# A change to a kernel

A Trainium2 kernel in raw Bass. Each change is traced through the code before it is run; then its result is given, and at the end why.

## The inputs

From the reference program:

~~~python
D_MODEL = 1024
BATCH = 1
SEQ = 512
DEPTH = 1
N_HEADS = 8
HEAD_DIM = 64
ATTN_WIDTH = N_HEADS * HEAD_DIM
IDX_HEADS = 4
IDX_DIM = 64
TOPK_MAX = 256
Q_BLOCK = 128
POOL_WINDOWS = (2, 4, 8, 16)
POOL_GROUPS = 4
POOL_GROUP_DIM = 128
POOL_WIDTH = POOL_GROUPS * POOL_GROUP_DIM
D_FF = 2816
CONV_WIDTH = 3
EPS = 1e-6
N_MOD = 6
IN_SIZES = (ATTN_WIDTH, ATTN_WIDTH, ATTN_WIDTH,
            IDX_HEADS * IDX_DIM, IDX_DIM, IDX_HEADS,
            POOL_WIDTH,
            D_MODEL, D_MODEL)
IN_TOTAL = sum(IN_SIZES)
kernel_name = "hybrid_dsa_pool_convffn_block"
_drawn_inputs = setup_inputs
def setup_inputs(seed: int = 0) -> dict:
    key = jax.random.key(seed)
    ks = jax.random.split(key, 20)
    f = jnp.float32
    D = D_MODEL
    nrm = lambda k, shape, fan: jax.random.normal(k, shape, f) * (fan ** -0.5)
    return {
        "x": jax.random.normal(ks[0], (BATCH, SEQ, D), f),
        "c": jax.random.normal(ks[1], (BATCH, D), f),
        "w_ada": nrm(ks[2], (DEPTH, D, N_MOD * D), D) * 0.5,
        "b_ada": jax.random.normal(ks[3], (DEPTH, N_MOD * D), f) * 0.02,
        "norm1_g": 1.0 + 0.05 * jax.random.normal(ks[4], (DEPTH, D), f),
        "w_in": nrm(ks[5], (DEPTH, D, IN_TOTAL), D),
        "q_norm_g": 1.0 + 0.05 * jax.random.normal(ks[6], (DEPTH, HEAD_DIM), f),
        "k_norm_g": 1.0 + 0.05 * jax.random.normal(ks[7], (DEPTH, HEAD_DIM), f),
        "w_attn_br": nrm(ks[8], (DEPTH, ATTN_WIDTH, D), ATTN_WIDTH),
        "w_pool_grp": nrm(ks[9], (DEPTH, POOL_GROUPS, POOL_GROUP_DIM, POOL_GROUP_DIM), POOL_GROUP_DIM),
        "pool_scale": 1.0 + 0.1 * jax.random.normal(ks[10], (DEPTH, POOL_WIDTH), f),
        "w_pool_br": nrm(ks[11], (DEPTH, POOL_WIDTH, D), POOL_WIDTH),
        "w_out": nrm(ks[12], (DEPTH, D, D), D),
        "norm2_g": 1.0 + 0.05 * jax.random.normal(ks[13], (DEPTH, D), f),
        "w_up": nrm(ks[14], (DEPTH, D, 2 * D_FF), D),
        "conv_w": nrm(ks[15], (DEPTH, CONV_WIDTH, 2 * D_FF), CONV_WIDTH),
        "conv_b": jax.random.normal(ks[16], (DEPTH, 2 * D_FF), f) * 0.02,
        "w_down": nrm(ks[17], (DEPTH, D_FF, D), D_FF),
    }
def setup_inputs(seed=0):
    import zlib
    import numpy as np
    out = dict(_drawn_inputs(seed))
    spreads = {}
    factors = {'norm1_g': 3.005,
     'q_norm_g': 8.0,
     'k_norm_g': 8.0,
     'pool_scale': 3.569,
     'norm2_g': 3.736,
     'conv_b': 8.0}
    for name, (base, spread) in spreads.items():
        noise = np.random.default_rng([zlib.crc32(name.encode()), seed]).standard_normal(out[name].shape)
        drawn = base * np.exp(spread * noise) if base else spread * noise
        out[name] = __import__('jax').numpy.asarray(drawn.astype(out[name].dtype))
    for name, factor in factors.items():
        out[name] = (out[name] * factor).astype(out[name].dtype)
    return out
~~~

## The kernel

This version passes the check below. Parts that the changes do not touch are left out, as marked.

~~~python
from contextlib import ExitStack
import concourse.bass as bass
from concourse import mybir
F32 = mybir.dt.float32
F32R = mybir.dt.float32r
ALU = mybir.AluOpType
ACT = mybir.ActivationFunctionType
AX_X = mybir.AxisListType.X
P = 128
S, D, FF = 512, 1024, 2816
H, HD = 8, 64
IH = 4
TOPK = 128
TAPS = 3
EPS = 1e-6
NT = S // P
KD = D // P
KA = H * HD // P
KF = FF // P
NPAIR = H // 2
WINDOWS = (2, 4, 8, 16)
PAD = 16
# ... lines 23 to 31 left out
NSTAGE = 3
# ... lines 33 to 39 left out
STEPS = NT * H
SLOTS = STEPS + 5
ORDER = (0, 3, 1, 2)
# ... lines 43 to 48 stand in the diff
    if t < STEPS:
        p, n = divmod(t // 2, 4)
        return ("gp" if n < 2 else "pb", 2 * p + n % 2), "low" if t % 2 else "high"
    return {STEPS: (("ga", 0), "high"), STEPS + 1: (("ga", 0), "low"),
            STEPS + 3: (("ga", 1), "high"), STEPS + 4: (("ga", 1), "low")}.get(t)
class Schedule:
    def __init__(self):
        self.items = []
        self.units = []
        self.unit = {}
# ... lines 59 to 79 left out
    def group(self, g):
        self.units.append((1, g))
        self.item_of.append(None)
        self.unit["mg", g] = len(self.units) - 1
        self.opens((("mg", g), "dve"))
    def pair(self, w, kind, m, c0, nk, drain):
        self.load(w, (c0 + m * P,), 0, nk, [(kind, m), (kind, m + 1)])
        self.opens(((kind, m), drain), ((kind, m + 1), drain))
def schedule():
    s = Schedule()
    s.pair("in", "qi", 0, C_QI, KD, "dve")
    s.load("in", (C_KI,), 0, KD, [("kw", 0)])
    s.opens((("kw", 0), "dve"))
    for kind, c0, drain in (("q", C_Q, "dve"), ("k", C_K, "act")):
# ... lines 94 to 101 stand in the diff
        if m % 2 == 0:
            s.items.append(("w", "in", ((C_U if kind == "u" else C_V) + m * P,), 0, KD))
            s.last_use.append(None)
            staged[kind] = len(s.items) - 1
        s.units.append((KD, m % 2))
        s.item_of.append(staged[kind])
        s.unit[kind, m] = len(s.units) - 1
        s.opens(((kind, m), "act"))
        if m % 2:
            s.last_use[staged[kind]] = ("unit", len(s.units))
    for p in range(KD // 2):
        s.pair("in", "gp", 2 * p, C_GP, KD, "act")
# ... lines 114 to 127 left out
        for k0 in range(0, KF, KD):
# ... lines 129 to 133 left out
def build_layer(nc, x, c, w_ada, b_ada, norm1_g, w_in, q_norm_g, k_norm_g, w_attn_br, w_pool_grp, pool_scale,
                w_pool_br, w_out, norm2_g, w_up, conv_w, conv_b, w_down, out):
    sch = schedule()
# ... lines 137 to 151 left out
    with ExitStack() as ctx:
# ... lines 153 to 164 left out
        ident = place("ident", [P, P], F32)
# ... lines 166 to 170 left out
        qgain = place("qgain", [P, 1], F32)
# ... lines 172 to 177 left out
        wi = place("wi", [P, NT * IH], F32)
# ... lines 179 to 184 left out
        hT = place("hT", [P, 2, KD, S], F32R)
# ... lines 186 to 188 left out
        def arena(name, shape, dt, kb):
            return place(name, shape, dt, base + int(kb * K1))
# ... lines 191 to 197 left out
                      for j, n in enumerate((2 * q, 2 * q + 1))] for q in range(KD // 2)]
        qT = arena("qT", [P, 2, KA, S], F32R, 0)
        kT = arena("kT", [P, 2, KA, S], F32R, 16)
# ... lines 201 to 211 stand in the diff
        iscore = arena("iscore", [P, NPAIRS - P], F32, 93)
        work = arena("work", [P, NPAIRS - P], F32, 97.5)
# ... lines 214 to 225 stand in the diff
        araw = arena("araw", [P, S], F32, 101)
        macc = arena("macc", [P, D], F32, 103)
        nrm = arena("nrm", [P, 2, S], F32, 97)
# ... lines 229 to 237 left out
        banks = [ctx.enter_context(nc.psum_tensor(f"bank{n}", [P, S], F32)) for n in range(8)]
        SC, PT, OB = banks[3:5], banks[5:7], banks[7]
# ... lines 240 to 252 left out
        drained = {"act": sem("drained_act"), "dve": sem("drained_dve")}
# ... lines 254 to 285 left out
        part_hi = sem("part_hi")
        wi_t = sem("wi_t")
        wi_row = sem("wi_row")
        wi_ok = sem("wi_ok")
        i_dot = sem("i_dot")
        i_relu = sem("i_relu")
        i_sum = sem("i_sum")
# ... lines 293 to 298 left out
        pad_ok = sem("pad_ok")
# ... lines 300 to 328 left out
        class Progress:
            def __init__(self, eng, step):
                self.eng, self.step, self.n, self.last = eng, step, {}, None
            def did(self, ins, signal=None):
                signal = self.step if signal is None else signal
                self.n[id(signal)] = self.n.get(id(signal), 0) + 1
                ins.then_inc(signal, 1)
                self.last = (signal, self.n[id(signal)])
                return self.last
            def settle(self, mark=None):
                signal, n = mark or self.last
                self.eng.wait_ge(signal, n)
        def bank(name):
            return banks[sch.chunk[name] % NBANK]
        def await_chunk(eng, name):
            eng.wait_ge(used, sch.unit[name] + 1)
        def await_drained(eng, name):
            who, n = drained_count[sch.chunk[name]]
            eng.wait_ge(drained[who], n)
        def await_bank(eng, name):
            if sch.chunk[name] >= NBANK:
                who, n = drained_count[sch.chunk[name] - NBANK]
                eng.wait_ge(drained[who], n)
# ... lines 352 to 373 left out
        def _(sp):
            def load_item(n):
                item = sch.items[n]
                if n >= NSTAGE:
                    kind, count = sch.last_use[n - NSTAGE]
                    sp.wait_ge({"mod": mod_sum, "unit": low}[kind], count)
# ... lines 380 to 385 left out
                _, w, columns, k0, k1 = item
                if len(columns) == 2:
                    for part, c0 in enumerate(columns):
                        sp.dma_start(slot[:, part * WU:(part + 1) * WU].rearrange("p (k n) -> p k n", n=P),
                                     weights[w][:, k0:k1, c0:c0 + P]).then_inc(stage_in[n % NSTAGE], 16)
# ... lines 391 to 393 left out
                sp.dma_start(slot[:, 0:(k1 - k0) * wide].rearrange("p (k n) -> p k n", n=wide),
                             weights[w][:, k0:k1, c0:c0 + wide]).then_inc(stage_in[n % NSTAGE], 16)
# ... lines 396 to 406 left out
            for r, src in ((V_Q, q_norm_g), (V_K, k_norm_g)):
                for half in range(2):
                    sp.dma_start(rows[r:r + 1, 0, half * HD:(half + 1) * HD], src).then_inc(rows_in, 16)
# ... lines 410 to 415 left out
            sp.dma_start(wgrp[:, :, :], w_pool_grp[0].rearrange("g c d -> c g d")).then_inc(wgrp_in, 16)
# ... lines 417 to 428 left out
        def _(pool):
            pool.memset(ident[:, :], 0.0).then_inc(consts, 1)
            pool.memset(cap[:, :], -TAKEN_BELOW).then_inc(consts, 1)
            pool.memset(halves[:, :], 1.0).then_inc(consts, 1)
            pool.memset(ones[:, :], 1.0).then_inc(consts, 1)
            pool.iota(dist[:, :], [[-1, S]], base=(NT - 1) * P, channel_multiplier=1,
                      allow_small_or_imprecise_dtypes=True).then_inc(consts, 1)
            pool.iota(invn[:, :], [[1, PAD]], base=1, channel_multiplier=0,
                      allow_small_or_imprecise_dtypes=True).then_inc(consts, 1)
            pool.wait_ge(consts, 6)
            pool.affine_select(out=ident[:, :], in_=ident[:, :], compare_op=ALU.not_equal, fill=1.0, base=0,
                               pattern=[[-1, P]], channel_multiplier=1).then_inc(consts, 1)
            pool.affine_select(out=cap[:, :], in_=cap[:, :], compare_op=ALU.is_ge, fill=FUTURE, base=0,
                               pattern=[[-1, P]], channel_multiplier=1).then_inc(consts, 1)
            pool.affine_select(out=halves[:, 0:1], in_=halves[:, 0:1], compare_op=ALU.is_gt, fill=0.0, base=HD,
                               pattern=[[0, 1]], channel_multiplier=-1).then_inc(consts, 1)
            pool.affine_select(out=halves[:, 1:2], in_=halves[:, 1:2], compare_op=ALU.is_ge, fill=0.0, base=-HD,
# ... lines 446 to 453 stand in the diff
                    n = summed[0]
                    pool.wait_ge(high, n + 1)
                    if n >= NRING:
                        pool.wait_ge(used, n - NRING + 1)
                    pool.tensor_tensor(unit_split(n, 1), unit_source(n), unit_split(n, 0).bitcast(F32),
                                       ALU.subtract).then_inc(low, 1)
                    summed[0] += 1
# ... lines 461 to 470 stand in the diff
                        pool.wait_ge(w_step, adds[0])
                    dst = wsum[0] if src is not wsum[0] else wsum[1]
                    last = 2 * have == WINDOWS[g]
                    ins = pool.tensor_tensor(dst[:, 2 * have - 1:], src[:, 2 * have - 1:],
                                             src[:, have - 1:PAD + S - have], ALU.add)
                    if last:
                        ins.then_inc(w_ok, 1)
                    else:
                        ins.then_inc(w_step, 1)
                        adds[0] += 1
                    src, have = dst, 2 * have
            def pooled_low(g):
                pool.wait_ge(p_hi, g + 1)
                pool.tensor_tensor(pooled[:, 1, :], pmean[:, :], pooled[:, 0, :].bitcast(F32),
                                   ALU.subtract).then_inc(p_lo, 1)
            def k_low(m):
                pool.wait_ge(k_hi, m + 1)
                pool.tensor_tensor(kT[:, 1, m, :], knorm[:, m % 2, :], kT[:, 0, m, :].bitcast(F32),
# ... lines 489 to 514 stand in the diff
            me = Progress(act, act_step)
            made = [0]
            def high_parts(upto):
                while made[0] < min(upto, len(sch.units)):
# ... lines 519 to 555 left out
            def h_high(which, shift):
                act.wait_ge(mod_ok, shift + (2 if shift == 0 else 1))
                for k in range(KD):
                    act.wait_ge(n_ok, which * KD + k + 1)
                    me.did(act.activation(hT[:, 0, k, :], nrm[:, k % 2, :], ACT.Identity,
                                          bias=mod[:, shift * KD + k:shift * KD + k + 1]), h_hi)
            h_high(0, 0)
            for m in range(2):
                chunk(("qi", m))
                me.did(act.activation(qiT[:, 0, m, :], bank(("qi", m))[:, :], ACT.Copy), part_hi)
            chunk(("kw", 0))
            b = bank(("kw", 0))
# ... lines 568 to 594 stand in the diff
                                      PT[m % 2][:, :].rearrange("p (t h d) -> p t h d", t=NT, h=2), ACT.Copy), v_hi)
            def v_raw(m):
                chunk(("v", m))
                if m >= 2:
                    act.wait_ge(v_t, m - 1)
                me.did(act.activation(vraw[:, m % 2, :], bank(("v", m))[:, :], ACT.Copy), drained["act"])
            def mixed(g):
                name = ("mg", g)
                chunk(name)
                me.did(act.activation(mix[:, 0, g, :], bank(name)[:, :], ACT.Copy,
                                      scale=vec[:, V_POOL + g:V_POOL + g + 1]), part_hi)
# ... lines 606 to 616 left out
            def u_raw(g):
                chunk(("u", g))
                if g >= 2:
                    act.wait_ge(p_ok, g - 1)
                me.did(act.activation(u[g % 2][:, PAD:PAD + S], bank(("u", g))[:, :], ACT.Copy), drained["act"])
            def pooled_high(g):
                act.wait_ge(p_ok, g + 1)
                if g:
                    act.wait_ge(used, sch.unit["mg", g - 1] + 1)
                me.did(act.activation(pooled[:, 0, :], pmean[:, :], ACT.Copy), p_hi)
            u_raw(0)
            act.wait_ge(qk_mean, 1)
# ... lines 629 to 659 stand in the diff
                if t == 0:
                    act.wait_ge(sel_ok, NT - 1)
                if t >= 2:
                    act.wait_ge(exp_ok, t - 1)
                me.did(act.activation(logit[:, t % 2, 0:n], dsel[:, offset(i):offset(i + 1)], ACT.Copy,
                                      scale=alibi[:, i * H + h:i * H + h + 1]), linear)
            alibi_terms(0)
            def gate(n):
# ... lines 668 to 670 left out
                me.did(act.activation(tga[:, n % 2, :], bank(("ga", n))[:, :], ACT.Tanh, scale=0.5), drained["act"])
            for t in range(SLOTS):
# ... lines 673 to 691 left out
                if 2 <= t < STEPS + 2:
                    n = (step_of(t - 2)[1] + 1) * P
                    act.wait_ge(prob_t, t - 1)
                    if t == 2:
                        act.wait_ge(k_lo, KA)
# ... lines 697 to 703 left out
                if t and filler(t - 1) and filler(t - 1)[1] == "low":
                    name = filler(t - 1)[0]
                    chunk(name)
                    if name[0] == "gp":
                        me.did(act.activation(ypool[:, name[1], :], bank(name)[:, :], ACT.Tanh, scale=0.5),
                               drained["act"])
# ... lines 710 to 722 left out
            for m in range(KD):
                chunk(("wo", m))
                await_drained(act, ("wo", m))
# ... lines 726 to 731 left out
            def last_tap(kind, m, y):
                col = m if kind == "ua" else KF + m
                chunk((kind, m))
                me.did(act.activation(y[:, m % 2, :], bank((kind, m))[:, :], ACT.Identity,
                                      bias=conv[:, TAPS * 2 * KF + col:TAPS * 2 * KF + col + 1],
                                      scale=conv[:, (TAPS - 1) * 2 * KF + col:(TAPS - 1) * 2 * KF + col + 1]), y_tap)
# ... lines 738 to 740 left out
            for m in range(KF):
# ... lines 742 to 747 left out
                await_drained(act, ("ua", m))
# ... lines 749 to 760 left out
        def _(dve):
# ... lines 762 to 845 left out
            def low_of(out_ap, full, hi, signal):
                me.did(dve.tensor_tensor(out_ap, full, hi.bitcast(F32), ALU.subtract), signal)
            for m in range(2):
                dve.wait_ge(part_hi, m + 1)
                low_of(qiT[:, 1, m, :], bank(("qi", m))[:, :], qiT[:, 0, m, :], drained["dve"])
            dve.wait_ge(part_hi, 4)
            b = bank(("kw", 0))
            me.did(dve.tensor_tensor(kiT[HD:P, 1, :], b[0:HD, :], kiT[0:HD, 0, :].bitcast(F32), ALU.subtract))
            low_of(kiT[0:HD, 1, :], b[0:HD, :], kiT[0:HD, 0, :], drained["dve"])
            dve.wait_ge(wi_t, 1)
# ... lines 856 to 876 stand in the diff
                    src = work if rounds[0] else iscore
                    me.settle()
                    found = [me.did(dve.max(top8[:, i, :], row_of(src, i))) for i in range(1, NT)]
                    for i in range(1, NT):
                        me.settle(found[i - 1])
# ... lines 882 to 897 stand in the diff
                dve.wait_ge(v_hi, m + 1)
                low_of(vS[:, :, 2 * m:2 * m + 2, 1, :], PT[m % 2][:, :].rearrange("p (t h d) -> p t h d", t=NT, h=2),
                       vS[:, :, 2 * m:2 * m + 2, 0, :], v_lo)
            def mixed(g):
                dve.wait_ge(part_hi, 4 + KA + g + 1)
                me.did(dve.scalar_tensor_tensor(out=mix[:, 1, g, :], in0=bank(("mg", g))[:, :],
                                                scalar=vec[:, V_POOL + g:V_POOL + g + 1], in1=mix[:, 0, g, :].bitcast(F32),
                                                op0=ALU.mult, op1=ALU.subtract), drained["dve"])
            def pool_mean(g):
                window = WINDOWS[g]
                src, own = wsum[g % 2], u[g % 2]
                dve.wait_ge(w_ok, g + 1)
                if g:
                    dve.wait_ge(p_lo, g)
                me.did(dve.scalar_tensor_tensor(out=pmean[:, window - 1:], in0=src[:, PAD + window - 1:],
                                                scalar=1.0 / window, in1=own[:, PAD + window - 1:],
                                                op0=ALU.mult, op1=ALU.subtract))
                me.did(dve.tensor_tensor(pmean[:, 0:window - 1], src[:, PAD:PAD + window - 1], invn[:, 0:window - 1],
                                         ALU.mult))
                me.settle()
                me.did(dve.tensor_tensor(pmean[:, 0:window - 1], pmean[:, 0:window - 1], own[:, PAD:PAD + window - 1],
                                         ALU.subtract), p_ok)
            def k_normed(m):
                dve.wait_ge(kroot_t, m + 1)
                if m >= 2:
                    dve.wait_ge(k_lo, m - 1)
                me.did(dve.scalar_tensor_tensor(out=knorm[:, m % 2, :], in0=kraw[:, m, :], scalar=vec[:, V_K:V_K + 1],
                                                in1=SC[m % 2][:, :], op0=ALU.mult, op1=ALU.mult), kn_ok)
            top_rounds(1)
            dve.wait_ge(qk_root, 1)
            me.did(dve.reciprocal(stat[:, 2, :], stat[:, 1, :]), qk_inv)
            for h in range(H):
                me.did(dve.tensor_scalar(alibi[:, :].rearrange("p (t h) -> p h t", h=H)[:, h, :],
                                         stat[:, 1, :].rearrange("p (t h) -> p h t", h=2 * H)[:, h, :],
# ... lines 932 to 948 stand in the diff
                me.did(dve.tensor_scalar(dsel[:, offset(i):offset(i + 1)], row_of(work, i), TAKEN_BELOW, BIG,
                                         ALU.is_gt, ALU.mult))
            me.settle()
# ... lines 952 to 961 stand in the diff
                if t >= 7 and t % NT == 3:
                    h = t // NT - 1
                    dve.wait_ge(head_lo, h + 1)
                    r = (h % 2) * HD
                    me.did(dve.tensor_tensor(araw[r:r + HD, :], OB[0:HD, :], araw[r:r + HD, :], ALU.add), head_ok)
                if t < STEPS:
# ... lines 968 to 971 left out
                    me.did(dve.tensor_tensor_reduce(logit[:, t % 2, 0:n], logit[:, t % 2, 0:n], SC[t % 2][:, 0:n],
                                                    1.0, TAKEN, ALU.add, ALU.max, smax[:, t:t + 1]), logit_ok)
# ... lines 974 to 992 left out
                if t and filler(t - 1) and filler(t - 1)[1] == "low" and filler(t - 1)[0][0] == "pb":
# ... lines 994 to 996 left out
                    dve.wait_ge(drained["act"], drained_count[sch.chunk["gp", m]][1])
                    me.did(dve.scalar_tensor_tensor(out=ypool[:, m, :], in0=ypool[:, m, :], scalar=1.0,
                                                    in1=bank(name)[:, :], op0=ALU.add, op1=ALU.mult),
                           drained["dve"])
# ... lines 1001 to 1009 left out
            for m in range(KD):
# ... lines 1011 to 1013 left out
                dve.wait_ge(drained["act"], drained_count[sch.chunk["ga", m]][1])
                if m >= 2:
                    dve.wait_ge(m_lo, m - 1)
                me.did(dve.scalar_tensor_tensor(out=msum[:, m % 2, :], in0=tga[:, m % 2, :], scalar=1.0,
                                                in1=bank(("ab", m))[:, :], op0=ALU.add, op1=ALU.mult), drained["dve"])
# ... lines 1019 to 1024 left out
            for m in range(KD):
# ... lines 1026 to 1028 left out
                me.did(dve.scalar_tensor_tensor(out=xT[:, m, :], in0=bank(("wo", m))[:, :],
                                                scalar=mod[:, 2 * KD + m:2 * KD + m + 1], in1=xT[:, m, :],
                                                op0=ALU.mult, op1=ALU.add), drained["dve"])
# ... lines 1032 to 1038 left out
            def first_taps(kind, m, y):
                col = m if kind == "ua" else KF + m
                dve.wait_ge(y_tap, 2 * m + (1 if kind == "ua" else 2))
                for back in (1, 2):
# ... lines 1043 to 1045 left out
                    me.did(dve.scalar_tensor_tensor(out=y[:, m % 2, back:], in0=bank((kind, m))[:, 0:S - back],
                                                    scalar=w, in1=y[:, m % 2, back:], op0=ALU.mult, op1=ALU.add),
                           drained["dve"] if back == 2 else None)
# ... lines 1049 to 1051 left out
            for m in range(KF):
# ... lines 1053 to 1057 left out
                me.settle()
                me.did(dve.tensor_tensor(ya[:, m % 2, :], ya[:, m % 2, :], yb[:, m % 2, :], ALU.mult), g_ok)
            gu_low(KF - 1)
            for m in range(KD):
                await_chunk(dve, ("dn", m))
                me.did(dve.scalar_tensor_tensor(out=xT[:, m, :], in0=bank(("dn", m))[:, :],
                                                scalar=mod[:, 5 * KD + m:5 * KD + m + 1], in1=xT[:, m, :],
# ... lines 1065 to 1074 stand in the diff
            def low_products(n, out_bank, rhs, k0=0, last=True):
                nk = sch.units[n][0]
                lo = unit_split(n, 1)
                pe.wait_ge(low, n + 1)
                for k in range(nk):
                    mm = pe.matmul(out_bank[:, :], lo[:, k, :], rhs[:, 0, k0 + k, :], start=False,
                                   stop=last and k == nk - 1)
                mm.then_inc(used, 1)
            def product(name, rhs):
                await_bank(pe, name)
                high_products(sch.unit[name], bank(name), rhs)
                low_products(sch.unit[name], bank(name), rhs)
            def first_products(names, which):
                for name in names:
                    await_bank(pe, name)
                    pe.wait_ge(high, sch.unit[name] + 1)
                    pe.wait_ge(low, sch.unit[name] + 1)
                for k in range(KD):
# ... lines 1093 to 1098 left out
                    for name in names:
                        mm = pe.matmul(bank(name)[:, :], unit_split(sch.unit[name], 0)[:, k, :], hT[:, 1, k, :],
                                       start=False, stop=k == KD - 1)
                        if k == KD - 1:
                            mm.then_inc(used, 1)
            pe.wait_ge(consts, 11)
            pe.wait_ge(c_in, 16)
            pe.transpose(banks[2][:, 0:KD], crow[:, :], ident[0:KD, 0:KD]).then_inc(c_t, 1)
            pe.wait_ge(x_in, 16 * NT)
            for k in range(KD):
                if k >= 4:
                    pe.wait_ge(x_kept[k % 2], (k - 4) // 2 + 1)
                for t in range(NT):
                    mm = pe.transpose((SC + PT)[k % 4][:, t * P:(t + 1) * P], xn[:, t, k * P:(k + 1) * P],
                                      ident[:, :])
                mm.then_inc(x_t, 1)
            def spread_roots(which):
                pe.wait_ge(diag_ok, NT * (which + 1))
                for t in range(NT):
                    mm = pe.matmul(SC[0][:, t * P:(t + 1) * P], ones[:, :], diag[:, t, :], start=True, stop=True)
                mm.then_inc(root_b, 1)
            def mod_columns(j):
# ... lines 1121 to 1125 left out
                for k in range(KD):
                    mm = pe.matmul((SC[0] if j == 2 else OB)[:, MC + k:MC + k + 1], macc[:, k * P:(k + 1) * P], ones[:, 0:1],
                                   start=True, stop=True)
                mm.then_inc(mod_col, 1)
# ... lines 1130 to 1134 left out
            pe.transpose(OB[:, 2 * P:2 * P + left], rows[0:left, 2, :], ident[0:left, 0:left]).then_inc(rows_t, 1)
            spread_roots(0)
            pe.wait_ge(c_silu, 1)
            for q in range(KD // 2):
                pe.wait_ge(ada_in[q][0], 16)
                for r in range(2):
                    k = 2 * q + r
                    for half in range(2):
                        mm = pe.matmul(banks[half][0:1, :], csil[:, k:k + 1],
                                       ada_first[q][0][:, r, half * S:(half + 1) * S],
                                       start=k == 0, stop=k == KD - 1)
            mm.then_inc(mod_first, 1)
            pe.wait_ge(mod_row, 2)
            for k in range(KD):
                mm = pe.matmul(banks[2][:, k:k + 1], mrow[:, k * P:(k + 1) * P], ones[0:1, 0:1], start=True, stop=True)
            mm.then_inc(mod_turn, 1)
            mod_columns(1)
# ... lines 1152 to 1175 stand in the diff
                    pe.wait_ge(wi_ok, 1)
                for t in range(NT):
                    mm = pe.matmul(OB[:, t * 2 * H + 2 * n:t * 2 * H + 2 * n + 2], sq[:, n % 2, t * P:(t + 1) * P],
# ... lines 1179 to 1189 stand in the diff
                    pe.wait_ge(v_lo, m - 1)
                for t in range(NT):
                    mm = pe.transpose(PT[m % 2][:, t * P:(t + 1) * P], vraw[:, m % 2, t * P:(t + 1) * P], ident[:, :])
                mm.then_inc(v_t, 1)
            def k_turn(m):
                pe.wait_ge(kroot_ok, m + 1)
                if m >= 2:
                    pe.wait_ge(kn_ok, m - 1)
                for t in range(NT):
                    mm = pe.transpose(SC[m % 2][:, t * P:(t + 1) * P], kroot[:, m % 2, t * P:(t + 1) * P], ident[:, :])
                mm.then_inc(kroot_t, 1)
            def group(g):
                pe.wait_ge(p_lo, g + 1)
                product(("mg", g), pooled[:, :, :].rearrange("p a (k n) -> p a k n", k=1))
            product(("u", 0), hT)
# ... lines 1205 to 1227 stand in the diff
                    r = slice((h % 2) * HD, (h % 2 + 1) * HD)
                    if t % (2 * NT) == 0:
                        pe.wait_ge(k_lo, h // 2 + 1)
                    if t < 2:
                        pe.wait_ge(kn_ok, KA)
# ... lines 1233 to 1237 left out
                    for a, b in THREE:
                        mm = pe.matmul(SC[t % 2][:, 0:(i + 1) * P], qT[r, a, h // 2, i * P:(i + 1) * P],
                                       kT[r, b, h // 2, 0:(i + 1) * P], start=(a, b) == (0, 0), stop=a == 1)
                    mm.then_inc(score, 1)
                if 2 <= t < STEPS + 2:
# ... lines 1243 to 1246 left out
                    for j in range(i + 1):
                        mm = pe.transpose(PT[t % 2][:, j * P:(j + 1) * P], prob[:, t % 2, j * P:(j + 1) * P],
                                          ident[:, :])
                    mm.then_inc(prob_t, 1)
                if filler(t):
                    name, part = filler(t)
                    if part == "high":
                        await_bank(pe, name)
                    (high_products if part == "high" else low_products)(
                        sch.unit[name], bank(name), mix if name[0] == "pb" else hT)
                if 3 <= t < STEPS + 3:
# ... lines 1258 to 1261 left out
                    for j in range(i + 1):
                        for part in range(2):
                            mm = pe.matmul(OB[:, i * P:(i + 1) * P], vS[:, j, h, :, :],
                                           pT[:, (t - 1) % 2, part, j * P:(j + 1) * P],
                                           start=j == 0 and part == 0, stop=j == i and part == 1)
                    mm.then_inc(pv_ok, 1)
# ... lines 1268 to 1277 left out
            def token_squares(m):
# ... lines 1279 to 1281 left out
                for t in range(NT):
                    mm = pe.matmul(OB[:, m * NT + t:m * NT + t + 1], sq2[:, m % 2, t * P:(t + 1) * P], ones[:, 0:1],
                                   start=True, stop=True)
                mm.then_inc(x2_sum, 1)
# ... lines 1286 to 1301 left out
            def out_turn(m):
                pe.wait_ge(drained["dve"], drained_count[sch.chunk["dn", m]][1])
                if m >= 2:
                    pe.wait_ge(out_ok, m - 1)
                for t in range(NT):
                    mm = pe.transpose(PT[m % 2][:, t * P:(t + 1) * P], xT[:, m, t * P:(t + 1) * P], ident[:, :])
                mm.then_inc(out_t, 1)
            for m in range(0, KD, 2):
                n = sch.unit["dn", m] - 4
                for k0 in range(0, KF, KD):
                    pe.wait_ge(gu_lo, min(k0 + KD, KF))
                    for half in range(2):
                        if k0 == 0:
                            await_bank(pe, ("dn", m + half))
# ... lines 1316 to 1344 left out
~~~

## The check

Each version is built for the chip and then run in the instruction-level simulator with its race detector on. The run must end, and the outputs must be finite and agree with the reference within bounds. A version can fail by a data race, a semaphore race, a deadlock, NaN or inf, wrong values, a read of memory that it has not written, or a refusal by the build. The simulator fills memory that was never written with NaN and refuses most reads of bytes that still belong to an earlier tile. The race detector takes semaphore waits and drains, with what follows from them, as order. Queue order serves between TensorE's matmuls and transposes, except in the row-tile case below; on another engine it does not order a compute instruction's write after an earlier compute instruction's read, whatever the distance. It also counts as data races, when nothing orders them, two engines on one PSUM bank and 32-partition quadrant, reads included; two matmuls from different row tiles of one tiling mode into one bank and quadrant; and two Pool instructions in which different Q7 cores both read or both write the same 16 partitions, the cores being counted from each operand's start partition. A wait on an engine's compute instruction covers its earlier compute instructions. Most reads of SBUF or PSUM bytes last written under another tensor's name are refused, padding included.

## Change 1, to the kernel above

~~~diff
--- before.py
+++ after.py
@@ -43,6 +43,8 @@
 MC, WC = 480, NT * 2 * H
 MOD2_SLOT = STEPS // 2 + 2
 ROW_LOADS = 11
+def index_steps(n):
+    return range(3 * (n - 1), 3 * n) if 1 <= n <= (NT - 1) * IH // 3 else ()
 def step_of(t):
     return t // NT, ORDER[t % NT]
 def filler(t):
@@ -94,8 +96,8 @@
         for m in range(0, KA, 2):
             s.pair("in", kind, m, c0, KD, drain)
     staged = {}
-    for kind, m in (("u", 0), ("u", 1), ("u", 2), ("mg", 0), ("u", 3), ("mg", 1), ("v", 0), ("mg", 2), ("v", 1),
-                    ("mg", 3), ("v", 2), ("v", 3)):
+    for kind, m in (("u", 0), ("u", 1), ("u", 2), ("u", 3), ("v", 0), ("mg", 0), ("v", 1), ("mg", 1), ("v", 2),
+                    ("mg", 2), ("v", 3), ("mg", 3)):
         if kind == "mg":
             s.group(m)
             continue
@@ -201,11 +203,11 @@
         vS = arena("vS", [P, NT, H, 2, HD], F32R, 32)
         kraw = arena("kraw", [P, KA, S], F32, 48)
         sq = arena("sq", [P, 2, S], F32, 56)
-        dist = arena("dist", [P, S], F32, 60)
-        wgrp = arena("wgrp", [P, KA, P], F32, 62)
+        dist = arena("dist", [P, S], F32, 76)
+        wgrp = arena("wgrp", [P, KA, P], F32, 78)
         qiT = arena("qiT", [P, 2, 2, S], F32R, 64)
         kiT = arena("kiT", [P, 2, S], F32R, 72)
-        vraw = arena("vraw", [P, 2, S], F32, 28)
+        vraw = arena("vraw", [P, 2, S], F32, 93)
         wiT = arena("wiT", [P, S], F32, 84)
         cap = arena("cap", [P, P], F32, 86.5)
         dsel = arena("dsel", [P, NPAIRS], F32, 88)
@@ -214,12 +216,12 @@
         relu = arena("relu", [P, 2, S], F32, 102)
         kroot = arena("kroot", [P, 2, S], F32, 80)
         knorm = arena("knorm", [P, 2, S], F32, 84)
-        u = [arena(f"u{n}", [P, PAD + S], F32, 16 + 2.0625 * n) for n in range(2)]
-        wsum = [arena(f"wsum{n}", [P, PAD + S], F32, 20.125 + 2.0625 * n) for n in range(2)]
-        pmean = arena("pmean", [P, S], F32, 24.25)
+        u = [arena(f"u{n}", [P, PAD + S], F32, 64 + 2.0625 * n) for n in range(2)]
+        wsum = [arena(f"wsum{n}", [P, PAD + S], F32, 68.125 + 2.0625 * n) for n in range(2)]
+        pmean = arena("pmean", [P, S], F32, 72.25)
         pooled = arena("pooled", [P, 2, S], F32R, 103)
-        mix = arena("mix", [P, 2, KA, S], F32R, 64)
-        ypool = arena("ypool", [P, KD, S], F32, 48)
+        mix = arena("mix", [P, 2, KA, S], F32R, 48)
+        ypool = arena("ypool", [P, KD, S], F32, 64)
         pT = arena("pT", [P, 2, 2, S], F32R, 80)
         logit = arena("logit", [P, 2, S], F32, 93)
         prob = arena("prob", [P, 2, S], F32, 97)
@@ -446,8 +448,6 @@
                                pattern=[[0, 1]], channel_multiplier=1).then_inc(consts, 1)
             pool.affine_select(out=dsel[:, 0:P], in_=dist[:, (NT - 1) * P:S], compare_op=ALU.is_ge, fill=BIG, base=0,
                                pattern=[[-1, P]], channel_multiplier=1).then_inc(consts, 1)
-            pool.memset(u[0][:, 0:PAD], 0.0).then_inc(pad_ok, 1)
-            pool.memset(u[1][:, 0:PAD], 0.0).then_inc(pad_ok, 1)
             summed = [0]
             def low_parts(upto):
                 while summed[0] < upto:
@@ -461,10 +461,11 @@
             adds = [0]
             def window_sums(g):
                 pool.wait_ge(drained["act"], drained_count[sch.chunk["u", g]][1])
-                if g == 0:
-                    pool.wait_ge(pad_ok, 2)
-                else:
+                if g:
                     pool.wait_ge(p_ok, g)
+                if g < 2:
+                    pool.memset(u[g][:, 0:PAD], 0.0).then_inc(pad_ok, 1)
+                    pool.wait_ge(pad_ok, g + 1)
                 src, have = u[g % 2], 1
                 while have < WINDOWS[g]:
                     if have > 1:
@@ -489,26 +490,25 @@
                                    ALU.subtract).then_inc(k_lo, 1)
             def through(name):
                 low_parts(sch.unit[name] + 1)
-            through(("mg", 0))
+            through(("u", 2))
             window_sums(0)
             through(("u", 3))
+            pooled_low(0)
             window_sums(1)
-            pooled_low(0)
+            through(("v", 0))
+            k_low(0)
+            window_sums(2)
+            k_low(1)
+            through(("mg", 0))
+            k_low(2)
+            k_low(3)
+            window_sums(3)
             through(("mg", 1))
-            window_sums(2)
-            through(("v", 0))
             pooled_low(1)
             through(("mg", 2))
-            window_sums(3)
-            through(("v", 1))
             pooled_low(2)
-            through(("v", 2))
+            through(("mg", 3))
             pooled_low(3)
-            through(("gp", 1))
-            k_low(0)
-            k_low(1)
-            k_low(2)
-            k_low(3)
             low_parts(len(sch.units))
         @block.scalar
         def _(act):
@@ -568,27 +568,28 @@
             me.did(act.activation(wiT[0:IH, :], b[HD:HD + IH, :], ACT.Copy), wi_row)
             me.did(act.activation(kiT[0:HD, 0, :], b[0:HD, :], ACT.Copy), part_hi)
             me.did(act.activation(kiT[HD:P, 0, :], b[0:HD, :], ACT.Copy), part_hi)
-            def indexer(i):
-                for h in range(IH):
-                    n = (i - 1) * IH + h
-                    act.wait_ge(i_dot, n + 1)
-                    if n >= 2:
-                        act.wait_ge(i_sum, n - 1)
-                    me.did(act.activation(relu[:, n % 2, 0:(i + 1) * P], SC[n % 2][:, 0:(i + 1) * P], ACT.Relu,
-                                          scale=HD ** -0.5), i_relu)
+            def index_relu(n):
+                i = n // IH + 1
+                act.wait_ge(i_dot, n + 1)
+                if n >= 2:
+                    act.wait_ge(i_sum, n - 1)
+                me.did(act.activation(relu[:, n % 2, 0:(i + 1) * P], SC[n % 2][:, 0:(i + 1) * P], ACT.Relu,
+                                      scale=HD ** -0.5), i_relu)
             for n in range(2 * KA):
                 kind, m = ("q", n) if n < KA else ("k", n - KA)
                 name = (kind, m)
+                for k in index_steps(n)[:2]:
+                    index_relu(k)
                 chunk(name)
                 if n >= 2:
                     act.wait_ge(sq_used, n - 1)
                 me.did(act.activation(sq[:, n % 2, :], bank(name)[:, :], ACT.Square), sq_ok)
                 if kind == "q":
                     me.did(act.activation(qT[:, 0, m, :], bank(name)[:, :], ACT.Copy, scale=qgain[:, 0:1]), part_hi)
-                    for i in {0: (1, 2), 1: (3,)}.get(m, ()):
-                        indexer(i)
                 else:
                     me.did(act.activation(kraw[:, m, :], bank(name)[:, :], ACT.Copy), drained["act"])
+                for k in index_steps(n)[2:]:
+                    index_relu(k)
             def v_high(m):
                 act.wait_ge(v_t, m + 1)
                 me.did(act.activation(vS[:, :, 2 * m:2 * m + 2, 0, :],
@@ -629,31 +630,22 @@
             me.did(act.activation(stat[:, 1, :], stat[:, 0, :], ACT.Sqrt), qk_root)
             u_raw(1)
             pooled_high(0)
-            u_raw(2)
-            mixed(0)
-            pooled_high(1)
-            u_raw(3)
-            mixed(1)
-            pooled_high(2)
-            v_raw(0)
-            mixed(2)
-            pooled_high(3)
-            v_raw(1)
-            v_high(0)
-            mixed(3)
             k_spread(0)
             k_spread(1)
-            v_raw(2)
-            v_high(1)
+            u_raw(2)
             k_high(0)
             k_spread(2)
-            v_raw(3)
-            v_high(2)
             k_high(1)
             k_spread(3)
-            v_high(3)
+            u_raw(3)
             k_high(2)
             k_high(3)
+            for g in range(KA):
+                v_raw(g)
+                mixed(g)
+                if g < KA - 1:
+                    pooled_high(g + 1)
+                v_high(g)
             def alibi_terms(t):
                 h, i = step_of(t)
                 n = (i + 1) * P
@@ -856,21 +848,21 @@
             me.did(dve.tensor_scalar(wi[:, :], OB[:, WC:WC + NT * IH], IH ** -0.5, None, ALU.mult), wi_ok)
             def row_of(tensor, i):
                 return tensor[:, offset(i) - P:offset(i + 1) - P]
-            def indexer(i):
+            def index_sum(n):
+                i, h = n // IH + 1, n % IH
                 acc = row_of(iscore, i)
-                for h in range(IH):
-                    n = (i - 1) * IH + h
-                    dve.wait_ge(i_relu, n + 1)
+                dve.wait_ge(i_relu, n + 1)
+                me.settle()
+                w = wi[:, i * IH + h:i * IH + h + 1]
+                r = relu[:, n % 2, 0:(i + 1) * P]
+                if h == 0:
+                    me.did(dve.tensor_scalar(acc, r, w, None, ALU.mult), i_sum)
+                else:
+                    me.did(dve.scalar_tensor_tensor(out=acc, in0=r, scalar=w, in1=acc, op0=ALU.mult, op1=ALU.add),
+                           i_sum)
+                if h == IH - 1:
                     me.settle()
-                    w = wi[:, i * IH + h:i * IH + h + 1]
-                    r = relu[:, n % 2, 0:(i + 1) * P]
-                    if h == 0:
-                        me.did(dve.tensor_scalar(acc, r, w, None, ALU.mult), i_sum)
-                    else:
-                        me.did(dve.scalar_tensor_tensor(out=acc, in0=r, scalar=w, in1=acc, op0=ALU.mult, op1=ALU.add),
-                               i_sum)
-                me.settle()
-                me.did(dve.tensor_tensor(acc[:, i * P:], acc[:, i * P:], cap[:, :], ALU.min))
+                    me.did(dve.tensor_tensor(acc[:, i * P:], acc[:, i * P:], cap[:, :], ALU.min))
             rounds = [0]
             def top_rounds(n):
                 for _ in range(n):
@@ -882,16 +874,17 @@
                         me.did(dve.match_replace(out=row_of(work, i), in_to_replace=top8[:, i, :],
                                                  in_values=row_of(src, i), imm_value=TAKEN))
                     rounds[0] += 1
-            for m in range(KA):
-                dve.wait_ge(part_hi, 4 + m + 1)
-                me.did(dve.scalar_tensor_tensor(out=qT[:, 1, m, :], in0=bank(("q", m))[:, :], scalar=qgain[:, 0:1],
-                                                in1=qT[:, 0, m, :].bitcast(F32), op0=ALU.mult, op1=ALU.subtract),
-                       drained["dve"])
-                for i in {0: (1, 2), 1: (3,)}.get(m, ()):
-                    indexer(i)
-                if m >= 2:
-                    top_rounds(1)
-            top_rounds(7)
+            for n in range(2 * KA):
+                for k in index_steps(n)[:2]:
+                    index_sum(k)
+                if n < KA:
+                    dve.wait_ge(part_hi, 4 + n + 1)
+                    me.did(dve.scalar_tensor_tensor(out=qT[:, 1, n, :], in0=bank(("q", n))[:, :], scalar=qgain[:, 0:1],
+                                                    in1=qT[:, 0, n, :].bitcast(F32), op0=ALU.mult, op1=ALU.subtract),
+                           drained["dve"])
+                for k in index_steps(n)[2:]:
+                    index_sum(k)
+            top_rounds(6)
             dve.wait_ge(sq_used, 2 * KA)
             me.did(dve.tensor_scalar(stat[:, 0, :], OB[:, 0:NT * 2 * H], 1.0 / HD, EPS, ALU.mult, ALU.add), qk_mean)
             def v_low(m):
@@ -932,17 +925,18 @@
                                          -slope(h), None, ALU.mult))
             pool_mean(0)
             top_rounds(1)
+            k_normed(0)
+            k_normed(1)
             pool_mean(1)
-            mixed(0)
             top_rounds(1)
-            pool_mean(2)
-            mixed(1)
-            top_rounds(1)
-            pool_mean(3)
-            mixed(2)
-            top_rounds(1)
-            v_low(0)
-            mixed(3)
+            k_normed(2)
+            k_normed(3)
+            top_rounds(2)
+            for g in range(2):
+                mixed(g)
+                pool_mean(g + 2)
+                v_low(g)
+                top_rounds(2)
             top_rounds(TOPK // 8 - rounds[0])
             me.settle()
             for i in range(1, NT):
@@ -952,10 +946,10 @@
             for i in range(1, NT):
                 me.did(dve.tensor_tensor(dsel[:, offset(i):offset(i + 1)], dsel[:, offset(i):offset(i + 1)],
                                          dist[:, (NT - 1 - i) * P:S], ALU.add), sel_ok)
-            for m in range(1, KA):
-                v_low(m)
-                k_normed(m - 1)
-            k_normed(KA - 1)
+            mixed(2)
+            v_low(2)
+            mixed(3)
+            v_low(3)
             for t in range(SLOTS):
                 if t == MOD2_SLOT:
                     mod_vector(2)
@@ -1065,10 +1059,10 @@
                                                 op0=ALU.mult, op1=ALU.add), drained["dve"])
         @block.tensor
         def _(pe):
-            def high_products(n, out_bank, rhs, k0=0, first=True):
+            def high_products(n, out_bank, rhs, k0=0, first=True, ks=None):
                 hi = unit_split(n, 0)
                 pe.wait_ge(high, n + 1)
-                for k in range(sch.units[n][0]):
+                for k in ks or range(sch.units[n][0]):
                     for part in range(2):
                         pe.matmul(out_bank[:, :], hi[:, k, :], rhs[:, part, k0 + k, :],
                                   start=first and k == 0 and part == 0, stop=False)
@@ -1152,24 +1146,24 @@
             pe.wait_ge(mod_ok, 2)
             first_products((("qi", 0), ("qi", 1)), 0)
             product(("kw", 0), hT)
-            pe.wait_ge(wi_row, 1)
-            for t in range(NT):
-                mm = pe.transpose(OB[:, WC + t * IH:WC + (t + 1) * IH], wiT[0:IH, t * P:(t + 1) * P],
-                                  ident[0:IH, 0:IH])
-            mm.then_inc(wi_t, 1)
+            def wi_turn():
+                pe.wait_ge(wi_row, 1)
+                for t in range(NT):
+                    mm = pe.transpose(OB[:, WC + t * IH:WC + (t + 1) * IH], wiT[0:IH, t * P:(t + 1) * P],
+                                      ident[0:IH, 0:IH])
+                mm.then_inc(wi_t, 1)
             THREE = ((0, 0), (0, 1), (1, 0))
-            def indexer(i):
-                for h in range(IH):
-                    n = (i - 1) * IH + h
-                    if n == 0:
-                        await_drained(pe, ("kw", 0))
-                    if n >= 2:
-                        pe.wait_ge(i_relu, n - 1)
-                    r = slice((h % 2) * HD, (h % 2 + 1) * HD)
-                    for a, b in THREE:
-                        mm = pe.matmul(SC[n % 2][:, 0:(i + 1) * P], qiT[r, a, h // 2, i * P:(i + 1) * P],
-                                       kiT[r, b, 0:(i + 1) * P], start=(a, b) == (0, 0), stop=a == 1)
-                    mm.then_inc(i_dot, 1)
+            def index_dot(n):
+                i, h = n // IH + 1, n % IH
+                if n == 0:
+                    await_drained(pe, ("kw", 0))
+                if n >= 2:
+                    pe.wait_ge(i_relu, n - 1)
+                r = slice((h % 2) * HD, (h % 2 + 1) * HD)
+                for a, b in THREE:
+                    mm = pe.matmul(SC[n % 2][:, 0:(i + 1) * P], qiT[r, a, h // 2, i * P:(i + 1) * P],
+                                   kiT[r, b, 0:(i + 1) * P], start=(a, b) == (0, 0), stop=a == 1)
+                mm.then_inc(i_dot, 1)
             def squares(n):
                 pe.wait_ge(sq_ok, n + 1)
                 if n == 0:
@@ -1179,11 +1173,22 @@
                                    halves[:, :], start=True, stop=True)
                 mm.then_inc(sq_used, 1)
             for n in range(2 * KA):
-                product(("q", n) if n < KA else ("k", n - KA), hT)
-                if n:
+                name = ("q", n) if n < KA else ("k", n - KA)
+                if index_steps(n):
+                    await_bank(pe, name)
+                    first, second, third = index_steps(n)
+                    high_products(sch.unit[name], bank(name), hT, ks=range(KD // 2))
+                    index_dot(first)
+                    high_products(sch.unit[name], bank(name), hT, ks=range(KD // 2, KD))
+                    index_dot(second)
+                    low_products(sch.unit[name], bank(name), hT)
+                    index_dot(third)
+                else:
+                    product(name, hT)
+                if n == 0:
+                    wi_turn()
+                else:
                     squares(n - 1)
-                for i in {0: (1, 2), 1: (3,)}.get(n, ()):
-                    indexer(i)
             def v_turn(m):
                 pe.wait_ge(drained["act"], drained_count[sch.chunk["v", m]][1])
                 if m >= 2:
@@ -1205,23 +1210,17 @@
             squares(2 * KA - 1)
             product(("u", 1), hT)
             product(("u", 2), hT)
-            group(0)
+            k_turn(0)
+            k_turn(1)
             product(("u", 3), hT)
-            group(1)
+            k_turn(2)
             product(("v", 0), hT)
-            group(2)
-            product(("v", 1), hT)
-            v_turn(0)
-            group(3)
-            product(("v", 2), hT)
-            v_turn(1)
-            k_turn(0)
-            product(("v", 3), hT)
-            v_turn(2)
-            k_turn(1)
-            v_turn(3)
-            k_turn(2)
             k_turn(3)
+            for g in range(KA):
+                group(g)
+                if g < KA - 1:
+                    product(("v", g + 1), hT)
+                v_turn(g)
             for t in range(SLOTS):
                 if t < STEPS:
                     h, i = step_of(t)
~~~

### Trace

1. Hunks in order.
 - `index_steps(n)` is new: n=1→0..2, 2→3..5, 3→6..8, 4→9..11, otherwise empty (12//3=4).
 - Unit order becomes u0,u1,u2,u3,v0,mg0,v1,mg1,v2,mg2,v3,mg3.
 - Arena: dist 76–78, wgrp 78–80, vraw 93–97, u 64–68.125, wsum 68.125–72.25, pmean 72.25–74.25, mix 48–64, ypool 64–80.
 - Pool: pad memsets move into `window_sums`; its low-part order changes.
 - ACT, DVE and PE: the index loop is interleaved with q/k; k_turn/k_spread/k_normed/k_high move before the v_turn and mg work.
 - `high_products` gains `ks`.

2. Staging of u and v. The loop loads an item when `m % 2 == 0` and sets `last_use` when m is odd. u0 loads, u1 closes; u2 loads, u3 closes; v0 loads, v1 closes; v2 loads, v3 closes. Items are ordered u0,u2,v0,v2. `last_use` for v0 is the unit count after v1, which includes mg0. Units are low-summed in order, so `low` ≥ that count follows. Load n waits on item n-3, and high parts for those units come earlier in the queue. This stays monotone.

3. Does the index loop on PE match ACT and DVE? At n=1: high k 0..3, dot0, high k 4..7, dot1, low, dot2. The flag `start=first and k == 0 and part == 0` is true only in the first half. Interleaved dots go to SC[n%2], banks 3 and 4, while q and k chunks use `banks[chunk % NBANK]`. SC is banks[3:5], so NBANK is presumably 3. The zero regions differ, so the accumulation is safe.
 `ks or range(...)`: a nonempty range is truthy. Good.

4. Deadlock test of the index steps. dot2 at PE n=1 waits i_relu≥1. ACT at n=1 does index_relu(0), index_relu(1), then chunk(q1), then square, copy, index_relu(2). PE dot0 and dot1 precede the low products. relu(0) needs dot0 only, and relu(1) needs dot1. But ACT's high parts: high_products of unit q1 second half needs no new signal, since high≥n+1 was already awaited. low_products(q1) waits low, from Pool, needing high of q1. Fine.
 At n=2, ACT does relu(3): needs dot3 on PE, which sits after `pe.wait_ge(high, n + 1)` for unit q2. ACT must have made high(q2) before relu(3). The printed helper is `chunk(name)`, whose body is left out (519–555); `high_parts(upto)` presumably runs NRING-limited ahead inside it. chunk(q1) ran last at n=1. With lookahead ≥1 high(q2) is made there; the passing code needed lookahead too, since PE moved from one unit to the next. For n=1, relu(0) before chunk(q1) needs high(q1), made by chunk(q0) under the same lookahead. Whether it is at least one is in unseen lines, though `used`-gated ring reuse of NRING ≥2 suggests it.
 relu(3) also waits i_sum≥2: DVE sum(0), sum(1) at n=1 come before its q-low. Fine. DVE sum(2) waits relu 2, which ACT issues after q1's copy. Fine. PE dot3 waits i_relu≥2, met; dot4 waits ≥3, relu(2) at ACT n=1. Fine.

5. `wi_turn` now comes after product(q0). DVE waits `wi_t` 1 and then sets wi_ok before its loop. PE product(q0) uses a bank that must be drained: chunk q0 minus 3 is qi0, qi1 or kw0. Those drains are DVE steps `low_of(qiT...)` and `low_of(kiT...)`, all before `dve.wait_ge(wi_t, 1)`. product(q0) and wi_turn need no wi_ok, so no cycle. product(q1) follows wi_turn and may await a DVE drain of kw0, also earlier.
 Bank check on OB: WC columns are 64 onwards, written by wi_turn, read by DVE, then squares(0) at n==0 waits wi_ok. PE squares(0) happens after n=1's unit. Good.

6. Does squares(n) meet ACT's `sq_used`? ACT n=2 waits sq_used≥1; before it relu(3), relu(4). PE n=2: dot3, dot4, low, dot5, squares(1). squares(0) is at PE n=1 after dot2. Fine. dot5 at PE n=2 waits i_relu≥4, met by relu(3) at ACT n=2 head. squares(1) needs sq_ok 2 from ACT n=1. ACT relu(5) comes after the copy, which needs `used`. Fine.
 Last trip n=4 is k0: dots 9,10,11. DVE n=4 does sum(9), sum(10), skips the q-low, sum(11). PE n=4 may await the bank of chunk k0-3 = q1, drained by DVE at n=1. PE n=5 awaits q2, n=6 awaits q3. All DVE n≤3, fine. k banks drain on ACT.

7. DVE `me.settle()` in index_sum: acc written earlier is settled before reading. On `h == IH - 1` the min settles first. For relu slot reuse: ACT n waits i_sum n-1, so it overwrites slot n%2 after sum n-2. SC[n%2] rewritten by PE after i_relu≥n-1, i.e. relu n-2 done. Sound. top_rounds(6) begins with settle covering the last min.

8. Top rounds count: 6 + top_rounds(1) before qk_root + 1 + 1 + 2 + 2*2 = 15, total TOPK//8=16, remainder 1. Previously 2+7+1+4=14, remainder 2. Positive. Good.

9. Arena occupancy. qiT 64–72 and kiT 72–76 are read by PE index dots until dot11 at PE n=4. u0 is 64–66.0625: ACT u_raw(0) writes it after chunk(("u",0)), meaning used≥unit u0+1, which PE signals after dot11; PE completion is in order. Ordered. u1 likewise. wsum written by Pool after drained act of u0. pmean 72.25 written after w_ok. Memset of u[g] pads by Pool comes after `drained["act"]` for u g. Fine. DVE writes of qiT/kiT preceded the PE reads, through drained kw0. ACT's kiT reads none.
 Is the pad race-free with ACT? u_raw writes PAD onward, the memset 0:PAD; distinct bytes.
 consts count: the memsets used pad_ok, so `consts` 11 is unchanged.

10. dist 76–78: iota at the beginning by Pool, wgrp 78–80 DMA at the beginning. What lay at 76–80 early? Lines 191–197 hold `ada_first` views and others unseen. dist formerly 60–62, wgrp 62–64, kept from the beginning through. Whether 76–80 is free early cannot be seen; the original qiT..kiT end at 76, mix was 64–80 late, so 76–80 was used by mix (and possibly early items). ypool at 64–80 now covers dist and wgrp: first ypool write is gp0 at ypool[:,0] 64–66, filler t=1. dist last read: DVE dsel sel_ok before the head loop. ypool m=6 (76–78) is written at t far on; ACT waited `sel_ok` NT-1 at alibi_terms(0). Ordered. wgrp 78–80 last read: its split into mg units, high by ACT, low by Pool (unit_source subtract). ypool[7] is written by ACT after chunk gp7, which implies used>mg3, whose low part completed. Ordered.
 ypool m=0 at 64–66 over u0: readers are Pool sums and DVE pool_mean. ACT waited p_ok≥4 in pooled_high(3), which covers DVE. Pool's reads precede w_ok, waited by DVE. ypool[2] at 68–70 over wsum0: written by Pool, read by DVE before p_ok. pmean 72.25–74.25 in ypool[4],[5]: DVE, ACT and Pool's pooled_low(3) read it; PE group(3) waits p_lo≥4, ACT mixed(3) through used. Ordered.

11. mix 48–64 covers kraw 48–56 and sq 56–60. Formerly dist and wgrp occupied 60–64. mix is [P,2,KA,S]: mix[:,0,g] at 48+2g, mix[:,1,g] at 56+2g. ACT mixed(0) writes 48–50 = kraw[0]. kraw[0] is read by k_normed(0) on DVE; ACT k_high(0) waits kn_ok presumably, and ACT k_high(3) precedes the loop. kn_ok≥4 thus covers all. mix[:,1,0] at 56–58 over sq[0]: written by DVE, sq read by PE squares, DVE waited sq_used 8. The ACT writes of sq are before. Ordered.

12. vraw 93–97 overlaps iscore 93–97.5. iscore holds NPAIRS-P columns; offset widths 128+256+384+512=1280, minus 128 = 1152 floats = 4.5 KiB, so 93–97.5. Readers: first top round `src = work if rounds[0] else iscore`, max and match_replace. Are later rounds reading iscore? No, they use work. ACT v_raw(0) runs after k_high(3), i.e. after kn_ok; all rounds so far ≥6 are complete when k_normed signals, as the wait covers earlier instructions. Ordered. logit is 93–97 later, over vraw: logit written by ACT at alibi_terms(0), after v_high(3) which waits v_t≥4, so PE's transposes are done. Does dsel selection use iscore? Printed lines use work only. Good.
 Is `work` 97.5–102 disturbed? nrm 97–101 is early. relu 102–106; pooled 103–107; araw 101–103 and prob 97–101 late. pooled_high(0) on ACT writes 103 over relu: p_ok≥1 from DVE follows all sums. Ordered. araw, prob writes are gated by sel_ok.

13. kroot 80–84, knorm 84–88. kroot was 80, wiT 84–86, cap 86.5–87, dsel 88–93. knorm[1] = 86–88 overlaps cap; DVE writes both after index reads of cap: same-engine write after read of cap. knorm DVE write after DVE read of cap: many settles on later instructions between. Ordered. wiT read by PE, DVE waited wi_t. k_spread on ACT writes kroot at 80: who else uses it early? Formerly used later in time; now it comes before v. At 80–84 the original map lists pT at 80, late. Nothing printed between.

14. kT 16–32: k_high(m) writes kT[:,0,m] at 16+2m and Pool kT[:,1,m] at 24+2m. u, wsum, pmean (16–26.25) and vraw (28–32) formerly lay there and have left. vS 32–48 is written by v_high. Fine.

15. PSUM: SC[m%2] for k_turn. k_turn(0) waits kroot_ok≥1, whose source k_spread(0) sits after pooled_high(0) on ACT. Earlier SC contents, dot10 and dot11, are read by relu before ACT's spread. k_turn(2) waits kn_ok≥1. PT in v_turn: earlier PT use is the startup. v_turn(2) waits v_lo 1 and v_high(0)? DVE's v_low(0) waits v_hi 1. Good.
 squares bank OB: DVE stat read after sq_used 8. fine.

16. Cross-engine queue walk of the second phase.
 PE: u0, sq7, u1, u2, kt0, kt1, u3, kt2, v0, kt3, [g0, v1, vt0], [g1, v2, vt1], [g2, v3, vt2], [g3, vt3].
 ACT: u_raw0, qk_root, u_raw1, ph0, ks0, ks1, u_raw2, kh0, ks2, kh1, ks3, u_raw3, kh2, kh3, then v_raw0, mixed0, ph1, vh0, …
 DVE: pm0, round, kn0, kn1, pm1, round, kn2, kn3, rounds, mixed0, pm2, vl0, …, mixed1, pm3, vl1, …, mixed2, vl2, mixed3, vl3.
 Pool: ≤u2, ws0, ≤u3, pl0, ws1, ≤v0, kl0, ws2, kl1, ≤mg0, kl2, kl3, ws3, ≤mg1, pl1, …

17. u_raw(2) waits p_ok≥1: pm0, needs ws0, fine. u_raw(3) waits p_ok≥2: pm1, DVE after kn1; kn1 needs k_turn(1), from ks1. pm1 needs w_ok 2: ws1, after through(u3) and pl0. through(u3) needs high(u3), made by ACT in a chunk at latest u_raw(2) with lookahead; pl0 needs ph0, before. ws1's `p_ok` ≥1 fine. ACT u_raw2 needs used(u2). kh0 kn_ok 1, ks2 may need k_turn 1. PE k_turn(2) after u3 product: needs bank of u3's chunk minus 3 (u0, drained) and low(u3). Good.
 ws2 on Pool waits drained u2 and p_ok≥2: DVE pm1. Does pm1 need Pool beyond ws1? `if g: dve.wait_ge(p_lo, g)`, p_lo≥1: pl0, before ws1. Good. kn2 (DVE) waits `k_lo` ≥1: kl0, which on Pool sits after ws1 and ≤v0. through(v0) needs high(v0): ACT must make it by ring. ACT order reaching u_raw(3) needs only p_ok 2 and used(u3). Before it, ks3 has perhaps a wait on kroot use (k_turn 1), fine. high(v0) made in chunk(u3) at the latest with lookahead. kh0 needs kn_ok 1 only. If made only in chunk(u3): chunk(u3) needs used(u3), available. Good, so kl0 follows. kn3 waits k_lo≥2: kl1, after ws2. ws2 waits p_ok 2, met by pm1. kl1 needs k_hi 2: kh1, before u_raw3. Good.

18. Next, ws3 on Pool waits drained u3 and p_ok≥3. pm2 on DVE comes after mixed(0), which waits part_hi ≥ 4+KA+1: ACT mixed(0). That needs PE group(0): p_lo≥1, low(mg0), bank. Pool reaches through(mg0) before kl2, kl3, ws3. Good. kl2, kl3 need kh2, kh3; these need kn3. Fine. mg0's high: ACT chunk(v0) at v_raw0 precedes mixed0; lookahead one gives mg0. pm2 needs w_ok 3 (ws2) and p_lo≥2!! `if g: dve.wait_ge(p_lo, g)` with g=2 needs p_lo≥2, which is pl1. Pool's pl1 comes after ws3 and through(mg1). ws3 waits p_ok≥3 = pm2. Cycle: pm2 → pl1 → ws3 → pm2.

19. Check of the count. In the old order ws2 waited p_ok 2 and pl1 came before ws3. Now Pool is `window_sums(3)`, `through(("mg", 1))`, `pooled_low(1)`. In `window_sums(g)`: `if g: pool.wait_ge(p_ok, g)`, so g=3 waits p_ok≥3. p_ok is signalled once per pool_mean, so value 3 needs pool_mean(2). In pool_mean(2), `dve.wait_ge(p_lo, 2)`; p_lo is incremented only in `pooled_low`, and before window_sums(3) only pooled_low(0) ran, so p_lo=1. The first pmean write cannot issue. Deadlock on every schedule. Could the adds' last `p_ok` come from elsewhere? `p_ok` appears only at the end of pool_mean in the printed DVE code.

20. Forecast: no earlier race was found, since the arena moves closed in steps 9 to 14. The certain fault is the cycle among Pool `window_sums(3)`, DVE `pool_mean(2)` and Pool `pooled_low(1)`, all printed. The run is expected to stop with Pool waiting p_ok≥3 and DVE waiting p_lo≥2. A residual doubt is an earlier race at 76–80 in unseen startup lines.

Verdict before the run: it deadlocks (chance of passing: 3 in 100).

### Result

The version deadlocked.

~~~text
DeadlockException: Deadlock detected!
simulate(): machine quiescent with 46 timeline(s) still parked — deadlock:
  core 0 I-1029: parked on SemWait { wait: SyncWait { sync_type: semaphore, id: 164, ant_name: Some("v_t"), wait_mode: sem_ge_imm, wait_value: Some(1), wait_reg: None }, receive_overhead_ns: 8 }
  core 0 I-174: parked on SemWait { wait: SyncWait { sync_type: semaphore, id: 119, ant_name: Some("low"), wait_mode: sem_ge_imm, wait_value: Some(18), wait_reg: None }, receive_overhead_ns: 0 }
  core 0 I-2433: parked on SemWait { wait: SyncWait { sync_type: semaphore, id: 172, ant_name: Some("p_lo"), wait_mode: sem_ge_imm, wait_value: Some(2), wait_reg: None }, receive_overhead_ns: 7 }
[cut]
~~~

## Trying a fix

Steps 18 and 19 found this cycle. `p_lo` 2 in the message is DVE's `pool_mean(2)`; `v_t` 1 is ACT's `v_high(0)`, and `low` 18 covers unit 17, ("v", 1), both starved behind Pool's `window_sums(3)`. `pooled_low(1)` must precede it.

~~~diff
--- before.py
+++ after.py
@@ -503,7 +503,7 @@
             k_low(2)
             k_low(3)
-            window_sums(3)
             through(("mg", 1))
             pooled_low(1)
+            window_sums(3)
             through(("mg", 2))
             pooled_low(2)
~~~

`pooled_low(1)` needs only `p_hi` 2, which follows `mixed(0)` and `p_ok` 2, so `p_lo` 2 frees `pool_mean(2)`, whose `p_ok` 3 frees `window_sums(3)`. ACT now reaches `v_high(0)` before chunk v1, so high(v1) must be made ahead; the index steps that ran already leaned on such lookahead. The residual risk is a race first reached in the attention loop or at the moved `dist`, 76 to 78. Chance of passing: 84 in 100.

The patched version passed the check.

The run confirms the reorder: the cycle is gone and no second fault showed (the patched version was not run on a chip). The patch cures the fault. "`pooled_low(1)` needs only `p_hi` 2" leaves out `through(("mg", 1))` ahead of it, which waits for `high` 19. The lookahead in the forecast is a guess at left-out lines.

## Why change 1 failed

A queue that runs in order may not wait for a signal whose producer needs a later step of that same queue. Two waits meet here. `pool_mean(2)` waits for `p_lo` 2 before it rewrites the single `pmean`, which `pooled_low(1)` reads. `window_sums(3)` waits for `p_ok` 3 before it rewrites `wsum[0]`, which `pool_mean(2)` reads. Before the change Pool ran `pooled_low(1)` ahead of `window_sums(3)`, so both waits could be met. On a chip these waits are equally unsatisfiable; the Trainium skill's page on debugging hangs names that as a usual cause of a hang (not run).

The trace in hindsight. The forecast of a deadlock was right, and the deciding steps, 18 and 19, hold. The 15 top rounds before the remainder, the 4.5 KiB of `iscore` and the arena offsets recount correctly.

Step 3 guessed NBANK as 3. Steps 4, 17 and 18 rested on the lookahead inside the left-out `chunk`, and step 11 on an unseen wait in `k_high`. Step 10 left open the startup use of 76–80, repeated as a doubt in step 20. The patched version keeps those placements and passes, which settles that doubt and the order of the index steps as far as the check reaches.

To carry over. When work on several in-order queues is reordered, list for each wait that guards the reuse of a buffer (here `p_lo` for `pmean` and `p_ok` for `wsum`) the wait value and how many increments precede it on the producing queue. A step placed behind a wait that can be met only after that step has signalled closes a cycle.
